# A change to a kernel

A Trainium2 kernel in raw Bass. Each change is traced through the code before it is run; then its result is given, and at the end why.

## The inputs

From the reference program:

~~~python
D_MODEL = 1024
BATCH = 1
SEQ = 256
DEPTH = 2
GRID_W = 64
CTX_LEN = 256
N_MIXERS = 3
EXPAND = 2
E_WIDTH = EXPAND * D_MODEL
HEAD_DIM = 128
N_Q_HEADS = E_WIDTH // HEAD_DIM
N_KV_HEADS = max(1, N_Q_HEADS // 4)
Q_PER_KV = N_Q_HEADS // N_KV_HEADS
KV_WIDTH = N_KV_HEADS * HEAD_DIM
WINDOW = 128
ATTN_BLOCK = 128
ROPE_THETA = 10000.0
S5_GROUP = 16
S5_GROUPS = E_WIDTH // S5_GROUP
S5_STATE = 64
S5_CHUNK = 128
HG_HEAD_DIM = 128
HG_HEADS = E_WIDTH // HG_HEAD_DIM
HG_CHUNK = 64
ATTN_IN = 2 * E_WIDTH + 2 * KV_WIDTH
S5_IN = 2 * E_WIDTH
HG_IN = 5 * E_WIDTH
NORM_EPS = 1e-5
NEG_INF = -1e30
A_GROUPS = 8
A_GROUP_DIM = 64
A_WIDTH = A_GROUPS * A_GROUP_DIM
A_CHUNK = 128
B_HEADS = 8
B_HEAD_DIM = 64
B_WIDTH = B_HEADS * B_HEAD_DIM
B_BRANCHES = ((128, 1), (512, 4), (2048, 16))
B_BLOCK = 128
C_HEADS = 4
C_DK = 128
C_DV = 256
C_GATE_RANK = 16
C_TAU = 16.0
C_CHUNK = 64
D_FF = 2816
CONV_W = 3
EPS = 1e-6
NEG = -1e30
N_EVEN = (DEPTH + 1) // 2
N_ODD = DEPTH // 2
def setup_inputs(seed=0):
    out = dict(first_inputs(seed))
    for name, value in second_inputs(seed + 1).items():
        if name != "x":
            out[name + "_2"] = value
    return out
def setup_inputs(seed=0):
    import zlib
    import numpy as np
    out = dict(_drawn_inputs(seed))
    spreads = {}
    factors = {'ctx': 8.0,
     'c_ctx': 4.273,
     'ada_b': 8.0,
     'attn_sink': 8.0,
     's5_w_in': 3.814,
     's5_lam_re': 64.0,
     's5_lam_im': 64.0,
     's5_log_step': 64.0,
     's5_b_re': 64.0,
     's5_b_im': 64.0,
     's5_c_re': 64.0,
     's5_c_im': 64.0,
     's5_d': 4.176,
     's5_glu_w': 8.0,
     's5_glu_b': 8.0,
     'ev_a_ln_g_2': 3.061,
     'ev_a_ln_b_2': 8.0,
     'ev_q_g_2': 7.619,
     'ev_k_g_2': 7.746,
     'ffn_conv_b_2': 6.837}
    for name, (base, spread) in spreads.items():
        noise = np.random.default_rng([zlib.crc32(name.encode()), seed]).standard_normal(out[name].shape)
        drawn = base * np.exp(spread * noise) if base else spread * noise
        out[name] = jnp.asarray(drawn.astype(out[name].dtype))
    for name, factor in factors.items():
        out[name] = (out[name] * factor).astype(out[name].dtype)
    return out
~~~

## The kernel

This version passes the check below. Parts that the changes do not touch are left out, as marked.

~~~python
from contextlib import ExitStack, contextmanager
import numpy as np
import concourse.bass as bass
from concourse import mybir
F32 = mybir.dt.float32
F32R = mybir.dt.float32r
I32 = mybir.dt.int32
ALU = mybir.AluOpType
ACT = mybir.ActivationFunctionType
AX = mybir.AxisListType.X
P = 128
DM = 1024
# ... lines 13 to 29 left out
class Chain:
    def __init__(self, eng, sem, passed=None):
        self.eng, self.sem, self.base, self.k, self.passed = eng, sem, 0, 0, passed
# ... lines 33 to 39 left out
    def loop(self, trips, per):
        start = self.base + self.k
        with self.eng.Fori(0, trips) as i:
# ... lines 43 to 46 left out
class Core:
    def __init__(self, nc, ctx, d):
        self.nc, self.d = nc, d
        sb = lambda name, shape: ctx.enter_context(nc.sbuf_tensor(f"resident_{name}", shape, F32))
# ... lines 51 to 58 left out
    def load(self, eng, slot, src):
        eng.dma_start(self.ring[:, slot, :], src).then_inc(self.landed[slot], 16)
# ... lines 61 to 75 left out
        def sb(s, n, shape, dt=F32):
            return s.ctx.enter_context(nc.sbuf_tensor(f"{name}_{n}", shape, dt))
        def ps(s, n, shape):
            return s.ctx.enter_context(nc.psum_tensor(f"{name}_{n}", shape, F32))
        def sem(s, n):
            s.sems.append(nc.alloc_semaphore(name=f"{name}_{n}"))
            return s.sems[-1]
# ... lines 83 to 85 left out
def prefetch(core, eng, units):
    for s in range(2):
        core.load(eng, s, units[s])
def stream_loads(core, sp, tiles, groups, halves, ntt, mm_done, half_used):
    if halves == 2:
        with sp.Fori(0, groups - 1) as i:
            sp.wait_ge(half_used, i + 1)
            core.load(sp, 0, tiles[i * 2 + 2])
            sp.wait_ge(mm_done, i * ntt + ntt)
            core.load(sp, 1, tiles[i * 2 + 3])
        return
    if groups > 3:
        with sp.Fori(0, (groups - 2) // 2) as i:
            for s in range(2):
                sp.wait_ge(mm_done, i * (2 * ntt) + (s + 1) * ntt)
                core.load(sp, s, tiles[i * 2 + 2 + s])
    for u in range(2 + (groups - 2) // 2 * 2, groups):
        sp.wait_ge(mm_done, (u - 1) * ntt)
        core.load(sp, u % 2, tiles[u])
def stream_products(core, pe, groups, halves, ntt, lhs, bank, mm_done, half_used, free, rows=P, after=None):
    def group(g, parity):
        for sem, n in free:
            pe.wait_ge(sem, g * n + 1)
        for h in range(halves):
            ub = parity * halves + h
            slot = ub % 2
            nth = (g * halves + h - slot) // 2 if isinstance(g, int) else None
            if nth is None:
                turn_tiles = halves
                pe.wait_ge(core.landed[slot], turn * (16 * turn_tiles) + 16 * (core.used[slot] + ub // 2 + 1))
            else:
                pe.wait_ge(core.landed[slot], 16 * (core.used[slot] + nth + 1))
# ... lines 118 to 126 left out
    if groups > 3:
        with pe.Fori(0, groups // 2) as turn:
# ... lines 129 to 137 left out
def stream_turns(eng, groups):
    def run(body):
        if groups > 3:
            with eng.Fori(0, groups // 2) as i:
# ... lines 142 to 150 left out
class Split:
    def __init__(self, core, ph, groups, halves, ntt, mm_done, src=None, lhs=None):
        self.core, self.groups, self.halves, self.ntt, self.mm_done, self.src = core, groups, halves, ntt, mm_done, src
        part = lambda name, shape: ph.sb(name, shape, F32R)
        self.w = [part("w_lead", [P, 2, HK, NW]), part("w_rest", [P, 2, HK, NW])]
        if src is not None:
            lhs = [part("x_lead", [P, halves * KT, ntt * P]), part("x_rest", [P, halves * KT, ntt * P])]
# ... lines 158 to 163 left out
    def loads(self, sp, tiles):
        n = self.groups * self.halves
        if n > 4:
            with sp.Fori(0, (n - 2) // 2) as i:
                for s in range(2):
                    sp.wait_ge(self.rest_made, i * 4 + 2 * (s + 1))
                    self.core.load(sp, s, tiles[i * 2 + 2 + s])
        for u in range(2 + (n - 2) // 2 * 2 if n > 4 else 2, n):
            sp.wait_ge(self.rest_made, 2 * (u - 1))
            self.core.load(sp, u % 2, tiles[u])
# ... lines 174 to 225 left out
    def turns(self, eng, ahead, body):
        looped = (self.groups - 2) // 2 if self.groups > 4 else 0
        if looped:
            with eng.Fori(0, looped) as i:
# ... lines 230 to 235 left out
    def products(self, pe, bank, free):
# ... lines 237 to 256 left out
        if looped:
            with pe.Fori(0, looped) as turn:
# ... lines 259 to 266 left out
def modulation(core, xc):
    nc, d = core.nc, core.d
    with phase(core, "ada") as ph:
# ... lines 270 to 279 left out
        ptab, qtab = ph.sb("ptab", [P, GD, 2, CH + 1]), ph.sb("qtab", [P, GD, 2 * CH])
# ... lines 281 to 338 left out
def modulated_transposes(core, name, layer, hT, xc, parts=None):
    nc = core.nc
    with phase(core, name) as ph:
        lead_made = ph.sem("lead_made")
        rest_made = ph.sem("rest_made")
        if parts is not None:
# ... lines 345 to 348 left out
        with ph.block() as block:
# ... lines 350 to 359 left out
            def _(act):
# ... lines 361 to 366 left out
                if parts is not None:
                    for h in range(2):
# ... lines 369 to 371 left out
                        nc.scalar.activation(parts[0][:, ks], hT[:, ks], ACT.Copy).then_inc(lead_made, 1)
            @block.vector
            def _(dve):
# ... lines 375 to 380 left out
                if parts is not None:
                    for h in range(2):
                        dve.wait_ge(lead_made, h + 1)
                        ks = slice(h * HK, (h + 1) * HK)
                        nc.vector.tensor_tensor(parts[1][:, ks], hT[:, ks], parts[0][:, ks].bitcast(F32), ALU.subtract).then_inc(rest_made, 1)
def attention_projection(core, hparts, q, kn, v, z):
    nc, d = core.nc, core.d
    with phase(core, "qkvz") as ph:
# ... lines 389 to 397 left out
        with ph.block() as block:
# ... lines 399 to 406 left out
            def _(act):
# ... lines 408 to 416 left out
                with act.Fori(0, 2) as i:
# ... lines 418 to 426 left out
            def _(dve):
# ... lines 428 to 431 left out
                def rotate(g, s, dst):
                    split.ahead_vector(dve, g, s)
                    for t in range(LT):
# ... lines 435 to 438 left out
                        nc.vector.tensor_tensor(straight[:, t, :].rearrange("p (h w) -> p h w", h=4), ps[s][t][:].rearrange("p (h w) -> p h w", h=4),
                                                cos[:, t, :].unsqueeze(1).to_broadcast([P, 4, P]), ALU.mult)
                        for b in range(2):
                            last = nc.vector.tensor_tensor(y4[:, :, :, b, :], x4[:, :, :, 1 - b, :],
                                                           tb(sin, b).unsqueeze(1).to_broadcast([P, 4, 2, 32]), ALU.mult)
# ... lines 444 to 460 left out
def attention(core, q, kn, v, z, kT, work, yzT):
    nc, d = core.nc, core.d
    SC = HD ** -0.5
    with phase(core, "attn") as ph:
# ... lines 465 to 489 left out
        def schedule(eng, chain, per, step):
            for i in (-1, 0, 1):
                step(i, i % 2)
            turns = (NH - 4) // 2
            loop = chain.loop(turns, per) if chain else eng.Fori(0, turns)
            with loop as n:
                for s in range(2):
                    step(n * 2 + 2 + s, s)
            for i in range(2 + 2 * turns, NH + 2):
                step(i, i % 2)
        def exists(i, shift=0):
            return not isinstance(i, int) or 0 <= i + shift < NH
        with ph.block() as block:
            @block.gpsimd
            def _(pool):
                heads = lambda h: nc.gpsimd.tensor_copy(qs.rearrange("p (t w) -> p t w", t=TT), q[:, :, bass.ts(h, HD)]).then_inc(qs_ready, 1)
                heads(0)
                with pool.Fori(0, NH - 1) as h:
# ... lines 508 to 510 left out
            def _(pe):
# ... lines 512 to 567 left out
                def step(i, s):
                    if exists(i, 1):
                        scores(i + 1)
                    if exists(i, -2):
                        turn_outputs(i - 2)
                    if exists(i):
                        turn_probabilities(i)
                    if exists(i, 2):
                        turn_queries(i + 2)
                    if exists(i, -1):
                        mix(i - 1, 1 - s)
                schedule(pe, None, 0, step)
            @block.scalar
            def _(act):
                act.dma_start(mask[:], d["attn_mask"][:]).then_inc(loads, 16)
                act.dma_start(sink[:], d["attn_sink"][0:1, :].to_broadcast([P, NH])).then_inc(loads, 16)
# ... lines 584 to 601 left out
                def step(i, s):
                    if exists(i, -2):
                        act.wait_ge(yz_turned, i)
                        nc.scalar.activation(yzT[:, i - 2, :], ps_t[:], ACT.Copy).then_inc(yzT_ready, 1)
                    if exists(i):
                        act.wait_ge(p_turned, i * 3 + 2)
                        act.wait_ge(pv_ready, i + 1)
                        nc.scalar.activation(pT[s][:, 0, :], ps_p[0][:], ACT.Copy).then_inc(pT_act, 1)
                    if exists(i, 2):
                        queries(i + 2)
                    if exists(i, 1):
                        exponentials(i + 1)
                act.wait_ge(q_turned, 1)
                nc.scalar.activation(qT[:], ps_t[:], ACT.Copy).then_inc(qT_ready, 1)
                schedule(act, None, 0, step)
            @block.vector
            def _(dve):
# ... lines 619 to 633 left out
                def step(i, s):
                    if exists(i):
                        dve.wait_ge(exp_ready, i + 1)
                        chain.run(nc.vector.tensor_tensor(tot[:], den[:], esk[:], ALU.add))
                        chain.run(nc.vector.reciprocal(rden[s][:], tot[:]))
                    if exists(i, 1):
                        maxima(i + 1)
                    if exists(i):
                        for b in (1, 2):
                            dve.wait_ge(p_turned, i * 3 + 2 + b)
                            if b == 1:
                                dve.wait_ge(pv_ready, i + 1)
                            nc.vector.tensor_copy(pT[s][:, b, :], ps_p[b][:]).then_inc(pT_dve, 1)
                    if exists(i, -1):
                        dve.wait_ge(pv_ready, i + 2)
                        dve.wait_ge(yz_turned, i)
                        for t in range(TT):
                            last = nc.vector.scalar_tensor_tensor(out=yz[:, t, :], in0=ps_y[:, t, :], scalar=rden[1 - s][:, t:t + 1],
                                                                  in1=z[:, t, bass.ts(i - 1, HD)], op0=ALU.mult, op1=ALU.mult)
                        last.then_inc(yz_ready, 1)
                schedule(dve, chain, 10, step)
# ... lines 655 to 665 left out
def residual_norm(core, name, layer, weights, tiles, xs, yzT, following):
    nc, d = core.nc, core.d
    n = len(xs)
    with phase(core, name) as ph:
# ... lines 670 to 681 left out
        with ph.block() as block:
# ... lines 683 to 690 left out
            def _(act):
                for r in rows:
                    act.dma_start(gate[:, r, :], d["mod"][layer:layer + 1, r, 2 * DM:3 * DM].to_broadcast([P, DM])).then_inc(rows_ready, 16)
                act.dma_start(g_row[:], d["ln_g"][layer:layer + 1, :].to_broadcast([P, DM])).then_inc(rows_ready, 16)
                act.dma_start(b_row[:], d["ln_b"][layer:layer + 1, :].to_broadcast([P, DM])).then_inc(rows_ready, 16)
# ... lines 696 to 719 left out
SG = 16
SN = E // SG
SS = 64
CH = 8
LC, CC = NL // CH, NC // CH
GD = 2 * SN
BG = 4
BD = 2 * BG
NB = SN // BG
# ... lines 729 to 776 left out
def s5_tables(core, ph, ptab, qtab, a8):
# ... lines 778 to 783 left out
    def on_scalar(act):
        act.dma_start(T["lr"][:], d["s5_lam_re"][:]).then_inc(loads, 16)
        act.dma_start(T["li"][:], d["s5_lam_im"][:]).then_inc(loads, 16)
        act.dma_start(T["dt"][:], d["s5_log_step"][:].to_broadcast([P, GD])).then_inc(loads, 16)
# ... lines 788 to 794 left out
    def on_vector(dve):
# ... lines 796 to 811 left out
        for part in (TP2, TP3):
            chain.run(v.scalar_tensor_tensor(out=V("r"), in0=V("k"), scalar=-part, in1=V("r"), op0=ALU.mult, op1=ALU.add))
# ... lines 814 to 837 left out
        for n in range(CH + 1):
            for r in range(2):
                k = n if r == 0 else CH - n
# ... lines 841 to 845 left out
            if n < CH:
# ... lines 847 to 852 left out
                for r in range(2):
                    i = n if r == 0 else CH - 1 - n
                    dst_r = qtab[:, :, i].rearrange("p (g r) -> p g r", r=2)[:, :, r]
                    dst_i = qtab[:, :, CH + i].rearrange("p (g r) -> p g r", r=2)[:, :, r]
# ... lines 857 to 870 left out
def s5_chunk_inputs(core, qtab, S, u8):
    nc, d = core.nc, core.d
    with phase(core, "s5a") as ph:
        def two(n, shape):
            return [ph.sb(f"{n}{s}", shape) for s in range(2)]
        bab = two("bab", [P, 2, BD, SG])
        uc = two("uc", [LC + CC, CH, BG * SG])
        uo = two("uo", [LC + CC, BG, P])
        ub = two("ub", [P, BG, LC + CC])
        w = two("w", [P, BD, P])
        wT = two("wT", [P, BD, P])
        parts = [[core.ring[:, s, m * BD * P:(m + 1) * BD * P].rearrange("p (g w) -> p g w", g=BD) for m in range(2)] for s in range(2)]
        ps_u = [ph.ps(f"ps_u{s}", [P, BG, LC + CC]) for s in range(2)]
        ps_w = [[ph.ps(f"ps_w{s}{i}", [P, BG, P]) for i in range(2)] for s in range(2)]
        ps_s = [ph.ps(f"ps_s{i}", [P, BD, LC + CC]) for i in range(2)]
# ... lines 886 to 888 left out
        cols = lambda b: bass.ts(b, BD)
        ident = core.ident
        spread_q = lambda b, part: qtab[:, cols(b), part * CH:(part + 1) * CH].unsqueeze(3).to_broadcast([P, BD, CH, SG])
        spread_b = lambda s, part: bab[s][:, part].unsqueeze(2).to_broadcast([P, BD, CH, SG])
        by_token = lambda m: m.rearrange("p g (i m) -> p g i m", i=CH)
        HB = NB // 2
        def steps(eng, step, lead):
            for b in range(-lead, 0):
                step(b, b % 2, None)
            with eng.Fori(0, HB - 1) as n:
                for s in range(2):
                    step(n * 2 + s, s, n)
            for b in (NB - 2, NB - 1):
                step(b, b % 2, HB - 1)
        def exists(b, shift):
            return not isinstance(b, int) or 0 <= b + shift < NB
        with ph.block() as block:
            @block.sync
            def _(sp):
                def loads(b, s):
                    sp.dma_start(bab[s][:], d["s5_bab"][b]).then_inc(b_landed[s], 16)
                    sp.dma_start(uc[s][:], d["u"].rearrange("(c i) n -> c i n", i=CH)[:, :, bass.ts(b, BG * SG)]).then_inc(u_landed[s], 16)
                for s in range(2):
                    loads(s, s)
                with sp.Fori(0, HB - 1) as n:
# ... lines 914 to 919 left out
                sp.wait_ge(w_made, NB + 2)
                prefetch(core, sp, d["s5_w_z"])
            @block.gpsimd
            def _(pool):
                with pool.Fori(0, HB) as n:
                    for s in range(2):
# ... lines 926 to 929 left out
                        nc.gpsimd.tensor_tensor(by_token(parts[s][1]), spread_q(b, 1), spread_b(s, 1), ALU.mult).then_inc(t2_made, 1)
            @block.vector
            def _(dve):
# ... lines 933 to 935 left out
                def weights(b, s, n):
                    dve.wait_ge(b_landed[s], n * 16 + 16)
                    dve.wait_ge(w_made, b + 1)
                    nc.vector.tensor_tensor(by_token(parts[s][0]), spread_q(b, 0), spread_b(s, 0), ALU.mult).then_inc(t1_made, 1)
# ... lines 940 to 943 left out
                    nc.vector.tensor_tensor(w[s][:], parts[s][0], parts[s][1], ALU.add).then_inc(w_made, 1)
                def step(b, s, n):
                    if exists(b, 2):
                        weights(b + 2, s, 0 if n is None else n + 1)
                    if exists(b, 0):
                        dve.wait_ge(s_made, b + 3)
                        by_dir = lambda r, steps: S[:, steps, cols(b)].rearrange("p s (g r) -> p g s r", r=2)[:, :, :, r]
                        of_dir = lambda r, chunks: ps_s[s][:].rearrange("p (g r) c -> p g r c", r=2)[:, :, r, chunks]
                        dve_copy(nc, by_dir(0, slice(CC, CC + LC)), of_dir(0, lat))
                        nc.vector.tensor_copy(by_dir(0, slice(0, CC)), of_dir(0, con))
                        nc.vector.tensor_copy(by_dir(1, slice(CC, CC + LC)), of_dir(1, lat)[:, :, ::-1])
                        nc.vector.tensor_copy(by_dir(1, slice(0, CC)), of_dir(1, con)[:, :, ::-1]).then_inc(s_kept, 1)
                steps(dve, step, 2)
            @block.scalar
            def _(act):
# ... lines 959 to 961 left out
                def order(b, s, n):
                    act.wait_ge(u_landed[s], n * 16 + 16)
                    act.wait_ge(turned, b + 1)
                    nc.scalar.activation(uo[s][:].rearrange("c g (i m) -> c g i m", i=CH)[:, :, ::-1, :],
                                         uc[s][:].rearrange("c i (g m) -> c g i m", g=BG), ACT.Copy).then_inc(u_ordered, 1)
                def step(b, s, n):
                    if exists(b, 2):
                        order(b + 2, s, 0 if n is None else n + 1)
                    if exists(b, 1):
                        act.wait_ge(turned, b + 4)
                        act.wait_ge(s_made, b + 2)
                        for i in range(2):
                            nc.scalar.activation(wT[1 - s][:, i * BG:(i + 1) * BG, :], ps_w[1 - s][i][:], ACT.Copy)
                        nc.scalar.activation(ub[1 - s][:], ps_u[1 - s][:], ACT.Copy).then_inc(wT_ready, 1)
                        for r, i in ((0, 0), (1, CH - 1)):
                            last = nc.scalar.activation(qtab[:, cols(b + 1), :].rearrange("p (g r) m -> p g r m", r=2)[:, :, r, :],
                                                        w[1 - s][:].rearrange("p (g r) m -> p g r m", r=2)[:, :, r, i * SG:(i + 1) * SG], ACT.Copy)
                        act.wait_ge(wT_ready, b + 4)
                        nc.scalar.activation(u8[:, bass.ts(b + 1, BG), :], ub[1 - s][:, :, 0:LC], ACT.Copy).then_inc(u_kept, 1)
                steps(act, step, 2)
            @block.tensor
            def _(pe):
                prime(pe, s_made, 2)
                prime(pe, turned, 2)
                def step(b, s, n):
                    if exists(b, 1):
                        pe.wait_ge(w_made, b + 4)
                        pe.wait_ge(u_ordered, b + 2)
                        pe.wait_ge(wT_ready, b + 2)
                        for c in range(BD):
                            nc.tensor.transpose(ps_w[1 - s][c // BG][:, c % BG, :], w[1 - s][:, c, :], ident[:])
                        for g in range(BG):
                            last = nc.tensor.transpose(ps_u[1 - s][:, g, :], uo[1 - s][:, g, :], ident[0:LC + CC, 0:LC + CC])
                        last.then_inc(turned, 1)
                    if exists(b, 0):
                        pe.wait_ge(wT_ready, b + 3)
                        pe.wait_ge(s_kept, b + 1)
                        for c in range(BD):
                            last = nc.tensor.matmul(ps_s[s][:, c, :], wT[s][:, c, :], ub[s][:, c // 2, :], start=True, stop=True)
                        last.then_inc(s_made, 1)
                steps(pe, step, 2)
def s5_carry(core, a8, S, hT):
    nc, d = core.nc, core.d
    CUT = (0, 112, 224, GD)
    with phase(core, "s5c") as ph:
        t1, t2 = ph.sb("t1", [P, GD]), ph.sb("t2", [P, GD])
        zb = [ph.sb(f"zb{s}", [P, LT, NW]) for s in range(2)]
        ps = [[ph.ps(f"ps{s}{t}", [P, NW]) for t in range(LT)] for s in range(2)]
        carried, pool_steps, pool_passed, mm_done, z_made = [ph.sem(n) for n in "carried pool_steps pool_passed mm_done z_made".split()]
        stored = [ph.sem(f"stored{s}") for s in range(2)]
        lo, hi = slice(0, SS), slice(SS, P)
        STEPS = CC + LC - 2
        G = E // NW
        with ph.block() as block:
            @block.vector
            def _(dve):
                ops = nc.vector
                a, b = slice(CUT[0], CUT[1]), slice(CUT[1], CUT[2])
                WORK = 10
                ops.memset(t2[:, b], 0.0).then_inc(carried, WORK)
                with dve.Fori(0, STEPS) as j:
                    def at(place, turn=0):
                        return j * WORK + ((turn + 1) * WORK + place + 1)
                    def times(c):
                        return [lambda: ops.tensor_tensor(t1[:, c], a8[:, 0, c], S[:, j, c], ALU.mult).then_inc(carried, 1),
                                lambda: ops.tensor_tensor(t2[lo, c], a8[hi, 1, c], S[hi, j, c], ALU.mult).then_inc(carried, 1),
                                lambda: ops.tensor_tensor(t2[hi, c], a8[lo, 1, c], S[lo, j, c], ALU.mult).then_inc(carried, 1)]
                    def add(c, t, step):
                        ops.tensor_tensor(S[:, step, c], S[:, step, c], t[:, c], ALU.add).then_inc(carried, 1)
                    a1, a2, a3 = times(a)
                    b1, b2, b3 = times(b)
                    dve.wait_ge(carried, at(7, -1))
                    a1()
                    a2()
                    dve.wait_ge(carried, at(9, -1))
                    add(b, t2, j)
                    dve.wait_ge(carried, at(0))
                    add(a, t1, j + 1)
                    a3()
                    dve.wait_ge(carried, at(2))
                    b1()
                    b2()
                    dve.wait_ge(carried, at(4))
                    add(a, t2, j + 1)
                    dve.wait_ge(carried, at(5))
                    add(b, t1, j + 1)
                    b3()
                dve.wait_ge(carried, STEPS * WORK + WORK)
                add_last = ops.tensor_tensor(S[:, STEPS, b], S[:, STEPS, b], t2[:, b], ALU.add)
                add_last.then_inc(carried, 1)
            @block.gpsimd
            def _(pool):
                chain = Chain(pool, pool_steps, pool_passed)
                c, ops = slice(CUT[2], CUT[3]), nc.gpsimd
                with chain.loop(STEPS, 5) as j:
                    chain.run(ops.tensor_tensor(t1[:, c], a8[:, 0, c], S[:, j, c], ALU.mult))
                    chain.run(ops.tensor_tensor(t2[lo, c], a8[hi, 1, c], S[hi, j, c], ALU.mult))
                    chain.run(ops.tensor_tensor(t2[hi, c], a8[lo, 1, c], S[lo, j, c], ALU.mult))
                    chain.run(ops.tensor_tensor(t1[:, c], t1[:, c], t2[:, c], ALU.add))
                    chain.run(ops.tensor_tensor(S[:, j + 1, c], S[:, j + 1, c], t1[:, c], ALU.add))
            @block.sync
            def _(sp):
                stream_loads(core, sp, d["s5_w_z"], G, 1, LT, mm_done, None)
                for g in range(G):
                    sp.wait_ge(z_made, LT + 1 + (g + 1) * LT)
                    sp.dma_start(d["z"].rearrange("(t p) n -> p t n", p=P)[:, :, g * NW:(g + 1) * NW], zb[g % 2][:]).then_inc(stored[g % 2], 16)
                for s in range(2):
                    sp.wait_ge(stored[s], 16 * G // 2)
            @block.scalar
            def _(act):
                prime(act, z_made, LT + 1)
                for g in range(G):
                    if g >= 2:
                        act.wait_ge(stored[g % 2], 16 * (g // 2))
                    for t in range(LT):
                        act.wait_ge(mm_done, g * LT + t + 1)
                        nc.scalar.activation(zb[g % 2][:, t, :], ps[g % 2][t][:], ACT.Silu).then_inc(z_made, 1)
            @block.tensor
            def _(pe):
                stream_products(core, pe, G, 1, LT, lambda k, t: hT[:, k, t * P:(t + 1) * P],
                                lambda s, t: ps[s][t], mm_done, None, [(z_made, LT)])
def s5_outputs(core, ptab, bbar, S, u8, feed):
    nc, d = core.nc, core.d
    W9 = (CH + 1) * SG
    EW = (2 * CH - 1) * SG
    NV = 4
# ... lines 1088 to 1094 stand in the diff
        yb = two("yb", [LC, CH, BG * SG])
        parts = [[core.ring[:, s, m * BD * W9:(m + 1) * BD * W9].rearrange("p (g m) -> p g m", g=BD) for m in range(2)] for s in range(2)]
        Em = [core.ring[0:SG, s, 2 * BD * W9:2 * BD * W9 + BG * EW].rearrange("p (g w) -> p g w", g=BG) for s in range(2)]
        ps_f = [ph.ps(f"ps_f{s}", [SG, BG, P]) for s in range(2)]
        ps_b = [ph.ps(f"ps_b{s}", [SG, BG, P]) for s in range(2)]
        ps_y = [ph.ps(f"ps_y{s}", [LC, BG, P]) for s in range(2)]
        lag0 = two("lag0", [SG, BG, SG])
# ... lines 1102 to 1116 stand in the diff
            with eng.Fori(0, TURNS) as n:
                for k in range(NV):
                    step(n * NV + k, k, n)
            for b in range(NV * TURNS, NB):
                step(b, b % NV, TURNS)
        def nth(n, k):
            return n * 2 + k // 2
        def exists(b, shift):
            return not isinstance(b, int) or 0 <= b + shift < NB
# ... lines 1126 to 1139 stand in the diff
                    if exists(b, 2):
                        sp.wait_ge(E_stored[s], nth(n, k + 2) * 16 + 16)
                        sp.wait_ge(y_made, b + 3)
                        sp.dma_start(T[s][:], windows(s)).then_inc(T_landed[s], 16)
# ... lines 1144 to 1152 stand in the diff
                    sp.wait_ge(y_stored[s], 16 * (NB // 2 + 1))
                prefetch(core, sp, d["s5_glu_w"])
            @block.gpsimd
# ... lines 1156 to 1177 stand in the diff
                        pass
                    else:
                        dve.wait_ge(y_made, b - 1)
                    nc.vector.tensor_tensor(V[k % NV][:], parts[s][0], parts[s][1], ALU.add).then_inc(V_made, 1)
                def step(b, k, n):
                    if exists(b, 3):
                        make_v(b + 3, k + 3, n)
                    if exists(b, 2):
                        s = k % 2
                        dve.wait_ge(k_made, b + 3)
                        dve.wait_ge(e_back, b + 3)
                        mid = Em[s][:, :, EW // 2 - SG // 2:EW // 2 + SG // 2]
                        nc.vector.tensor_tensor(lag0[s][:], ps_f[s][:, :, 0:SG], feed[:, bass.ts(b + 2, BG), :], ALU.add).then_inc(lag0_made, 1)
                        nc.vector.tensor_copy(Em[s][:, :, P:EW], ps_f[s][:, :, SG:P])
                        dve.wait_ge(lag0_made, b + 3)
                        nc.vector.tensor_tensor(mid, mid, lag0[s][:], ALU.add).then_inc(e_made, 1)
                make_v(0, 0, 0)
                dve.wait_ge(feed_made, 1)
                steps(dve, step)
            @block.scalar
            def _(act):
                def copy_bbar(b, s):
                    act.wait_ge(k_made, b - 1) if not isinstance(b, int) or b >= 2 else None
                    nc.scalar.activation(bs[s][:], bbar[:, cols(b), :], ACT.Copy).then_inc(bs_ready, 1)
                def copy_states(b, s):
                    act.wait_ge(y_made, b + 1)
                    back = S[:, CC - 1:CC + LC - 1, cols(b)].rearrange("p c (g r) -> p g r c", r=2)
                    hd = hs[s][:].rearrange("p (g r) c -> p g r c", r=2)
                    nc.scalar.activation(hd[:, :, 0, :], back[:, :, 0, :], ACT.Copy)
                    nc.scalar.activation(hd[:, :, 1, ::-1], back[:, :, 1, :], ACT.Copy)
                    nc.scalar.activation(us[s][:], u8[:, bass.ts(b, BG), :], ACT.Copy).then_inc(hs_ready, 1)
                def step(b, k, n):
                    s = k % 2
                    if exists(b, 3):
                        copy_bbar(b + 3, 1 - s)
                    if exists(b, 1):
                        copy_states(b + 1, 1 - s)
                    if exists(b, 2):
                        act.wait_ge(k_made, b + 3)
                        act.wait_ge(E_stored[s], nth(n, k + 2) * 16)
                        nc.scalar.activation(Em[s][:, :, 0:P], ps_b[s][:], ACT.Copy).then_inc(e_back, 1)
                    if exists(b, 0):
                        act.wait_ge(y_made, b + 3)
                        act.wait_ge(y_stored[s], nth(n, k) * 16 + 16)
                        nc.scalar.activation(yb[s][:].rearrange("c t (g n) -> c g t n", g=BG),
                                             ps_y[s][:].rearrange("c g (t n) -> c g t n", t=CH), ACT.Copy).then_inc(yb_made, 1)
                prime(act, yb_made, 2)
                copy_bbar(0, 0)
                steps(act, step)
            @block.tensor
            def _(pe):
                prime(pe, y_made, 2)
                def step(b, k, n):
                    s = k % 2
                    if exists(b, 2):
                        v = V[(k + 2) % NV]
                        pe.wait_ge(V_made, b + 5)
                        pe.wait_ge(bs_ready, b + 3)
                        pe.wait_ge(e_made, b + 3)
                        for g in range(BG):
                            nc.tensor.matmul(ps_f[s][:, g, :], bs[s][:, 2 * g, :], v[:, 2 * g, 0:P], start=True, stop=True)
                            last = nc.tensor.matmul(ps_b[s][:, g, :], bs[s][:, 2 * g + 1, :], v[:, 2 * g + 1, SG:W9], start=True, stop=True)
                        last.then_inc(k_made, 1)
                    if exists(b, 0):
                        v = V[k % NV]
                        pe.wait_ge(T_landed[s], nth(n, k) * 16 + 16)
                        pe.wait_ge(hs_ready, b + 1)
                        pe.wait_ge(yb_made, b + 1)
                        for g in range(BG):
                            nc.tensor.matmul(ps_y[s][:, g, :], hs[s][:, 2 * g, :], v[:, 2 * g, SG:W9], start=True, stop=False)
                            nc.tensor.matmul(ps_y[s][:, g, :], hs[s][:, 2 * g + 1, :], v[:, 2 * g + 1, 0:P], start=False, stop=False)
                            last = nc.tensor.matmul(ps_y[s][:, g, :], us[s][:, g, :], T[s][:, g, :], start=False, stop=True)
                        last.then_inc(y_made, 1)
                steps(pe, step)
def turn_tiles(pe, nc, src, bank, ident, tiles, turned, freed):
    for f in range(tiles):
        if f >= 2:
            pe.wait_ge(freed, f - 1)
        for t in range(LT):
            last = nc.tensor.transpose(bank(f)[:, t * P:(t + 1) * P], src(t, f), ident)
        last.then_inc(turned, 1)
def s5_gate(core, yzT):
    nc, d = core.nc, core.d
    with phase(core, "glu") as ph:
# ... lines 1262 to 1273 left out
        with ph.block() as block:
            @block.sync
            def _(sp):
                sp.dma_start(y[:], d["y"].rearrange("(t p) n -> p t n", p=P)).then_inc(loads, 16)
                sp.dma_start(bias[:], d["s5_glu_b"].to_broadcast([P, E])).then_inc(gates_in, 16)
# ... lines 1279 to 1377 left out
def project(core, name, weights, tiles, hT, dst, funcs, following, extra=None):
    nc, d = core.nc, core.d
    with phase(core, name) as ph:
# ... lines 1381 to 1387 left out
        with ph.block() as block:
# ... lines 1389 to 1407 left out
            def _(act):
# ... lines 1409 to 1416 left out
                for func, n in funcs:
                    if n >= 4 and at % 2 == 0 and n % 2 == 0 and at + n < tiles:
                        with act.Fori(0, n // 2) as i:
# ... lines 1420 to 1454 left out
def gated_mlp(core, zz, mixT):
    nc, d = core.nc, core.d
    with phase(core, "mlp") as ph:
# ... lines 1458 to 1465 left out
        with ph.block() as block:
            @block.sync
            def _(sp):
                sp.dma_start(g_row[:], d["ev_a_ln_g"].to_broadcast([P, AW])).then_inc(loads, 16)
                sp.dma_start(b_row[:], d["ev_a_ln_b"].to_broadcast([P, AW])).then_inc(loads, 16)
# ... lines 1471 to 1474 left out
            def _(pool):
                pool.wait_ge(loads, 80)
                nc.gpsimd.tensor_tensor(wsT[:], wsT[:], tri[:].unsqueeze(1).to_broadcast([P, AG, P]), ALU.mult).then_inc(masked, 1)
# ... lines 1478 to 1516 left out
def dilated_attention(core, zz, mixT):
# ... lines 1518 to 1520 left out
    with phase(core, "dil") as ph:
# ... lines 1522 to 1539 left out
        with ph.block() as block:
            @block.sync
            def _(sp):
                sp.dma_start(gq[:], d["ev_q_g"].to_broadcast([P, BHD])).then_inc(loads, 16)
                sp.dma_start(gk[:], d["ev_k_g"].to_broadcast([P, BHD])).then_inc(loads, 16)
# ... lines 1545 to 1547 left out
            def _(dve):
# ... lines 1549 to 1555 left out
                for t in range(LT):
                    for n, (c0, g) in enumerate(((Q0, gq), (K0, gk))):
                        blk = zz[:, t, c0:c0 + BW].rearrange("p (h w) -> p h w", w=BHD)
                        chain.run(nc.vector.tensor_tensor(blk, blk, rs[:, t, n * BH:(n + 1) * BH].unsqueeze(2).to_broadcast([P, BH, BHD]), ALU.mult))
                        nc.vector.tensor_tensor(blk, blk, g[:].unsqueeze(1).to_broadcast([P, BH, BHD]), ALU.mult).then_inc(normed, 1)
# ... lines 1561 to 1646 left out
def gla(core, zz, gaT, mixT):
    nc, d = core.nc, core.d
    K0, V0, R0 = CK, 2 * CK, 2 * CK + CV
    with phase(core, "gla") as ph:
# ... lines 1651 to 1670 left out
        S = {n: ph.sem(n) for n in names}
        with ph.block() as block:
            @block.sync
            def _(sp):
                for dst, src in ((wa2[:], d["od_w_a2"]), (ba[:], d["od_b_a"].to_broadcast([P, CK])), (g_row[:], d["od_head_g"].to_broadcast([P, CDV])),
# ... lines 1676 to 1726 left out
            def _(dve):
# ... lines 1728 to 1755 left out
                for h in range(CHD):
# ... lines 1757 to 1761 left out
                    v.tensor_tensor(att[:, a], att[:, a], sums[:].unsqueeze(1).to_broadcast([P, LT, P]), ALU.mult).then_inc(S["att_done"], 1)
# ... lines 1763 to 1783 left out
                for t in range(LT):
                    ob = o[:, t, :].rearrange("p (h w) -> p h w", h=CHD)
                    chain.run(v.tensor_tensor(ob, ob, rs[:, t, :].unsqueeze(2).to_broadcast([P, CHD, CDV]), ALU.mult))
                    chain.run(v.tensor_tensor(ob, ob, g_row[:].unsqueeze(1).to_broadcast([P, CHD, CDV]), ALU.mult))
# ... lines 1788 to 1815 left out
def conv_ffn(core, name, layer, hT, following):
    nc, d = core.nc, core.d
    with phase(core, name) as ph:
# ... lines 1819 to 1839 left out
        with ph.block() as block:
            @block.sync
            def _(sp):
# ... lines 1843 to 1846 left out
                def turn(u, s):
                    sp.wait_ge(w_rest_made, u * 2 + 2)
                    core.load(sp, s, weights[u + 2])
                    sp.wait_ge(wd_rest_made, u + 1)
                    sp.dma_start(wd[s][:], down[u + 2]).then_inc(wd_landed[s], 16)
                with sp.Fori(0, (NU - 2) // 2) as i:
# ... lines 1853 to 1860 left out
            def _(pe):
# ... lines 1862 to 1887 left out
                with pe.Fori(0, HU) as i:
# ... lines 1889 to 1898 left out
            def _(act):
# ... lines 1900 to 1920 left out
                with act.Fori(0, NU // 2) as i:
# ... lines 1922 to 1977 left out
def build(nc, d, out, start=0):
    for name, shape in (("mod", [2, 2, 3 * DM]), ("u", [NTOK, E]), ("y", [NL, E]), ("z", [NL, E]), ("ptab", [P, GD, 2, CH + 1]),
                        ("qtab", [P, GD, 2 * CH]), ("a8", [P, 2, GD]), ("lags", [2, SG, BG, (2 * CH - 1) * SG])):
        d[name] = nc.dram_tensor(name + "_scratch", shape, F32, kind="Internal").ap()
    with ExitStack() as ctx:
        core = Core(nc, ctx, d)
# ... lines 1984 to 1986 left out
        with ExitStack() as first:
# ... lines 1988 to 2006 left out
            ptab, qtab = within(first, "ptab", [P, GD, 2, CH + 1]), within(first, "qtab", [P, GD, 2 * CH])
# ... lines 2008 to 2012 left out
            s5_outputs(core, ptab, qtab, S, u8, hT[0:SG, 0:E // NTOK, :].rearrange("m k (g n) -> m (k g) n", n=SG))
# ... lines 2014 to 2068 left out
def laid_out(i):
# ... lines 2070 to 2084 left out
    batched = lambda m: m.reshape(SS, NB, BD, SG).transpose(1, 0, 2, 3)
# ... lines 2086 to 2088 left out
    o["s5_bab"], o["s5_cab"] = both(b["b_re"], b["b_im"]), both(c["c_re"], c["c_im"])
# ... lines 2090 to 2123 left out
~~~

## The check

Each version is built for the chip and then run in the instruction-level simulator with its race detector on. The run must end, and the outputs must be finite and agree with the reference within bounds. A version can fail by a data race, a semaphore race, a deadlock, NaN or inf, wrong values, a read of memory that it has not written, or a refusal by the build. The simulator fills memory that was never written with NaN and refuses most reads of bytes that still belong to an earlier tile.

## Change 1, to the kernel above

~~~diff
--- before.py
+++ after.py
@@ -1088,7 +1088,7 @@
     with phase(core, "s5d") as ph:
         def two(n, shape):
             return [ph.sb(f"{n}{s}", shape) for s in range(2)]
-        cab = two("cab", [P, 2, BD, SG])
+        cab = [ph.sb(f"cab{s}", [P, 2, BD, SG]) for s in range(NV)]
         V = [ph.sb(f"V{s}", [P, BD, W9]) for s in range(NV)]
         bs, hs, us = two("bs", [P, BD, SG]), two("hs", [P, BD, LC]), two("us", [P, BG, LC])
         T = two("T", [P, BG, P])
@@ -1102,15 +1102,16 @@
         lag0_made, feed_in, feed_made = ph.sem("lag0_made"), ph.sem("feed_in"), ph.sem("feed_made")
         names = "v1_made v2_made V_made bs_ready hs_ready k_made e_back e_made y_made yb_made passed".split()
         v1_made, v2_made, V_made, bs_ready, hs_ready, k_made, e_back, e_made, y_made, yb_made, passed = [ph.sem(n) for n in names]
-        c_landed, E_stored, T_landed, y_stored = [[ph.sem(f"{n}{s}") for s in range(2)] for n in ("c_landed", "E_stored", "T_landed", "y_stored")]
+        c_landed = [ph.sem(f"c_landed{s}") for s in range(NV)]
+        E_stored, T_landed, y_stored = [[ph.sem(f"{n}{s}") for s in range(2)] for n in ("E_stored", "T_landed", "y_stored")]
         cols = lambda b: bass.ts(b, BD)
         spread_p = lambda b, part: ptab[:, cols(b), part, :].unsqueeze(3).to_broadcast([P, BD, CH + 1, SG])
-        spread_c = lambda s, part: cab[s][:, part].unsqueeze(2).to_broadcast([P, BD, CH + 1, SG])
+        spread_c = lambda k, part: cab[k][:, part].unsqueeze(2).to_broadcast([P, BD, CH + 1, SG])
         by_power = lambda m: m.rearrange("p g (i m) -> p g i m", i=CH + 1)
         lags_at = d["lags"]
         def windows(s):
             return bass.AP(tensor=lags_at.tensor, offset=lags_at.offset + s * SG * BG * EW, ap=[[SG, CH], [BG * EW, SG], [EW, BG], [1, P]])
-        TURNS = NB // NV - 1
+        TURNS = NB // NV - 2
         def steps(eng, step):
             for b in (-2, -1):
                 step(b, b % NV, -1)
@@ -1126,14 +1127,14 @@
         with ph.block() as block:
             @block.sync
             def _(sp):
-                def load(b, s):
-                    sp.dma_start(cab[s][:], d["s5_cab"][b]).then_inc(c_landed[s], 16)
+                def load(b, k):
+                    sp.dma_start(cab[k][:], d["s5_cab"][b]).then_inc(c_landed[k], 16)
                 def step(b, k, n):
                     s = k % 2
-                    if exists(b, 4):
+                    if exists(b, 6):
                         sp.wait_ge(v1_made, b + 3)
                         sp.wait_ge(v2_made, b + 3)
-                        load(b + 4, s)
+                        load(b + 6, (k + 2) % NV)
                     if exists(b, 2):
                         sp.wait_ge(e_made, b + 5)
                         sp.dma_start(lags_at[s], Em[s]).then_inc(E_stored[s], 16)
@@ -1144,9 +1145,10 @@
                     if exists(b, 0):
                         sp.wait_ge(yb_made, b + 3)
                         sp.dma_start(d["y"].rearrange("(c t) n -> c t n", t=CH)[:, :, bass.ts(b, BG * SG)], yb[s][:]).then_inc(y_stored[s], 16)
+                for k in range(NV):
+                    load(k, k)
                 for s in range(2):
                     sp.sem_inc(y_stored[s], 16)
-                    load(s, s)
                 sp.dma_start(feed, d["s5_d"].to_broadcast([SG, E]).rearrange("m (g n) -> m g n", n=SG)).then_inc(feed_in, 16)
                 steps(sp, step)
                 for s in range(2):
@@ -1156,22 +1158,22 @@
             def _(pool):
                 pool.wait_ge(feed_in, 16)
                 nc.gpsimd.tensor_tensor(feed, feed, core.ident[0:SG, 0:SG].unsqueeze(1).to_broadcast([SG, SN, SG]), ALU.mult).then_inc(feed_made, 1)
-                with pool.Fori(0, NB // 2) as n:
-                    for s in range(2):
-                        b = n * 2 + s
-                        pool.wait_ge(c_landed[s], n * 16 + 16)
+                with pool.Fori(0, NB // NV) as n:
+                    for k in range(NV):
+                        b, s = n * NV + k, k % 2
+                        pool.wait_ge(c_landed[k], n * 16 + 16)
                         pool.wait_ge(V_made, b + 1)
                         pool.sem_inc(passed, 1)
-                        nc.gpsimd.tensor_tensor(by_power(parts[s][1]), spread_p(b, 1), spread_c(s, 1), ALU.mult).then_inc(v2_made, 1)
+                        nc.gpsimd.tensor_tensor(by_power(parts[s][1]), spread_p(b, 1), spread_c(k, 1), ALU.mult).then_inc(v2_made, 1)
             @block.vector
             def _(dve):
                 prime(dve, V_made, 2)
                 prime(dve, e_made, 2)
                 def make_v(b, k, n):
                     s = k % 2
-                    dve.wait_ge(c_landed[s], nth(n, k) * 16 + 16)
+                    dve.wait_ge(c_landed[k % NV], (n + k // NV) * 16 + 16)
                     dve.wait_ge(V_made, b + 1)
-                    nc.vector.tensor_tensor(by_power(parts[s][0]), spread_p(b, 0), spread_c(s, 0), ALU.mult).then_inc(v1_made, 1)
+                    nc.vector.tensor_tensor(by_power(parts[s][0]), spread_p(b, 0), spread_c(k % NV, 0), ALU.mult).then_inc(v1_made, 1)
                     dve.wait_ge(v1_made, b + 1)
                     dve.wait_ge(v2_made, b + 1)
                     if isinstance(b, int) and b < NV:
~~~

### Trace

1. The diff, hunk by hunk.
- `cab` goes from 2 to 4 buffers of `[P, 2, BD, SG]`.
- `c_landed` goes from 2 to 4 semaphores. `spread_c` is indexed by `k`.
- `TURNS` goes from `NB // NV - 1` to `NB // NV - 2`.
- sync: the refill moves from `b + 4` to `b + 6`, into slot `(k + 2) % NV`. Four first loads are issued ahead of the `y_stored` priming.
- gpsimd: the loop becomes `NB // NV` trips of NV, waiting on `c_landed[k]`.
- vector: `make_v` waits `c_landed[k % NV]` for `(n + k // NV) * 16 + 16`.

2. Constants. `SN` = 2048 // 16 = 128, `BG` = 4, so `NB` = 32. `NV` = 4 and `BD` = 8. `TURNS` was 7 and is now 8 - 2 = 6.

3. Space and operands. One cab buffer holds 2*8*16*4 = 1024 bytes per partition, so growth is 2 KiB per partition plus two semaphores. The phase total cannot be formed from the printed lines, and the growth is small. The operands stay fp32 SBUF views of the same shape on VectorE and GpSimd, so legality is unchanged.

4. First writers of the new buffers. `for k in range(NV): load(k, k)` fills cab[0..3] with blocks 0..3, each raising its `c_landed[k]` to 16. Pool at n=0, k=0..3 waits 16 on each. The DVE calls `make_v(0, 0, 0)`, which waits `c_landed[0]` >= 16. Step b=-2 has k=2, n=-1 and gives `make_v(1, 5, -1)`: slot 5 % 4 = 1, count (-1+1)*16+16 = 16. Step b=-1 gives `make_v(2, 6, -1)`: slot 2, count 16. Step b=0 gives `make_v(3, 3, 0)`: slot 3, count 16. Step b=1 gives `make_v(4, 4, 0)`: slot 0, count 32, the second load there. Every first read follows its own load.

5. Does a refill overwrite a cab still being read? Load b+6 replaces block b+2. At b=-2, sync waits `v1_made` and `v2_made` >= b + 3 = 1, so both readers of block 0 have finished, then issues load(4, (2+2)%4 = 0). In the middle, b=9 has k=1 and issues load(15, 3), after counts of 12 that cover block 11, the old tenant of slot 3. The previous load on that semaphore was waited for by those readers, so two loads never share a `c_landed`. The refill is sound.

6. Is a block out of range loaded from the register loop? `exists` returns true for a register b, so the loop must keep b+6 <= 31. The loop's last b is 4*6 - 1 = 23, giving 29. The tail uses Python integers: b=24 and b=25 load 30 and 31, and later ones fail `0 <= b + shift < NB`. This bound holds, and it accounts for the lower `TURNS`.

7. What does the lower `TURNS` do to the tail? The unchanged line is `for b in range(NV * TURNS, NB): step(b, b % NV, TURNS)`. Formerly that range was 28..31 with n=7, a single turn. It is now 24..31, eight blocks, all given n=6. For b=24..27 the turn is 24 // 4 = 6, which is right. For b=28..31 the turn should be 7, but n is 6 while k restarts at 0. Every count built from n is then one turn short there.

8. Which waits use n? On sync, `sp.wait_ge(E_stored[s], nth(n, k + 2) * 16 + 16)`. On tensor, `pe.wait_ge(T_landed[s], nth(n, k) * 16 + 16)`. On scalar, the `E_stored` and `y_stored` waits. On vector, `c_landed` in `make_v`. With `nth` = n*2 + k//2, each `nth` count drops by 2, or 32 in the semaphore; `c_landed` drops by 16.

9. Sync at b=28, k=0, n=6. The step issues `sp.dma_start(lags_at[s], Em[s])` for block 30 with s=0. Stores on E_stored[0] are for blocks 0, 2, ..., 30, so this is the 16th and finishes at 256. The wait asks nth(6, 2) = 13, so 13*16+16 = 224, which is block 26's store. Step b=26 (k=2, n=6) already waited nth(6, 4) = 14, so 240, for block 28. The value 224 is therefore already passed, and the wait holds nothing back. After `y_made` >= 31 the next DMA reads `windows(0)`, the same DRAM bytes. Does `y_made` order it? y_made 31 is the two primed plus blocks 0..28, and PE's block 28 never waits for block 30's store. Does the queue order it? The Trainium skill's DMA page says a DMA that reads what an earlier DMA wrote is not ordered even on one queue; only the completion semaphore orders it. The read of lags and its store are unordered.

10. DVE at b=28. `make_v(31, 3, 6)` waits `c_landed[3]` for (6+0)*16+16 = 112, the seventh load, block 27. Block 31 is the eighth load on slot 3 and lands at 128. Can another wait bring that landing to the DVE first? On `c_landed[3]` only Pool's block 31 waits 128, at n=7, and it passes that on as `v2_made` 32, which the DVE waits for only after its own read of cab[3]. So no wait on `c_landed[3]` itself orders that read after the load.

11. PE at b=28 waits T_landed[0] >= nth(6, 0)*16+16 = 208. The T DMA for block 28 is the fifteenth on that semaphore and lands at 240. The matmul with `T[s]` is not held for it. Its other waits, `hs_ready` and `yb_made`, come from scalar copies and do not depend on that DMA. The same shortfall recurs on both slots through b=31.

12. Scalar at b=28 waits y_stored[0] >= 208 in place of 240 before writing yb[0], which block 26's store DMA may still be reading. No wait became larger than its increments, so there is no block: each short wait is met, and `y_stored` at 16*(NB//2+1) = 272 is still reached by the prime plus 16 stores. Stale data and wrong values could follow, and T loads may share `T_landed` in flight, but those come after the unordered accesses.

13. Ranking. Blocks up to 27 are ordered and the deeper cab ring itself is sound. In the last four steps the waits are one turn short, so DMA writes of lags and T meet readers with nothing between them. On every schedule the lags store and window read at b=28 lack an ordering edge. The race detector should stop at one of these before any output is compared: a data race is expected.

Verdict before the run: it fails with a data race (chance of passing: 3 in 100).

### Result

The version failed with a data race.

~~~text
RaceCondition: Single-core race (core 0)
READ(s5d_T0) without proper synchronization with prior op WRITE(s5d_T0) that updates s5d_T_landed0 to 240, but this READ only waited on s5d_T_landed0 >= 224. The prior op is SDMA packets on HWDGE queue of SP (qSPDynamicHW) engines 0,1,2,3,4,5,6,7 (#229 on engine 0).
Prior Instruction I-4100 :  SP DMACopy wait:S[s5d_y_made]>=29 out=[dt.float32@s5d_T0_set:[[512, 128], [128, 4], [1, 128]]] in=[dt.float32@lags_scratch_set:[[16, 8], [240, 64], [1, 128]]] queue=qSPDynamicHW mode=Copy oob_is_err=True cce_op=AluOpType.bypass single_packet=False ant_dge_precooked=False  update:S[s5d_T_landed0]+=16
Current Instruction I-5050 :  PE Matmult out=[dt.float32@s5d_ps_y0_set:[[512, 32], [1, 128]]] in=[dt.float32@s5d_T0_set:[[512, 128], [1, 128]], dt.float32@s5d_us0_set:[[128, 128], [1, 32]]] start_tensor_calc=False stop_tensor_calc=True tile_size=(128, 32) tile_position=(0, 0) 
~~~

## Why change 1 failed

Another version passed the same check. Against the failing version:

~~~diff
--- before.py
+++ after.py
@@ -1119,7 +1119,7 @@
                 for k in range(NV):
                     step(n * NV + k, k, n)
             for b in range(NV * TURNS, NB):
-                step(b, b % NV, TURNS)
+                step(b, b % NV, b // NV)
         def nth(n, k):
             return n * 2 + k // 2
         def exists(b, shift):
~~~

Lowering `TURNS` from 7 to 6 stretches the unchanged tail `for b in range(NV * TURNS, NB): step(b, b % NV, TURNS)` from blocks 28..31 to 24..31. Blocks 28..31 then run with n=6 where they need 7.

PE's wait for T is `nth(n, k) * 16 + 16`. For block 28 it asks nth(6, 0) = 12, so 208. Block 28's T is the fifteenth load on `T_landed[0]` and lands at 240. The prior DMA, I-4100, waits `s5d_y_made` >= 29, which is step b=26 loading block 28. The 224 in the message is PE's highest earlier wait, at block 26 (nth(6, 2) = 13). So the matmul I-5050 reads T0 with nothing ordering it after that write.

The repair passes `b // NV`: n=7 gives nth(7, 0) = 14 and a wait of 240. That restores the ordering, so it is a cure. In the passing kernel the tail was one turn of NV blocks and `TURNS` was its right turn number.

The rule is in the Trainium skill's DMA page and the message: only the full completion count says the data has landed. A chip could therefore multiply a stale T. That was not run.

The trace in hindsight. Steps 7 and 11 decided it: the tail's turn number is one short, and PE waits 208 where 240 is needed. The message confirms step 11's pair. Step 13 put the lags accesses forward as the certain ones, while the detector reported the T0 read. The lags window read at b=28 waits `y_made` >= 31, hence for block 28's matmuls, so the T0 read precedes it. The other shortfalls named, at `E_stored`, `c_landed` and `y_stored`, were not reported in this run, which names one pair. The passing version has none of them: with n=7 the waits become 256, 128 and 240. The result leaves the four-deep `cab` ring unblamed. The counts that include primed increments, such as `y_made` >= 31, take the left-out body of `prime` on its name and argument.

To carry over. When a loop bound shrinks and an unrolled tail takes over the extra trips, recompute every wait count that takes the turn number as a parameter for each tail trip. A constant turn argument is right only while the tail is at most one turn long.
